# Group-0 boot phase: the transposed-x staging tiles are repacked two halves per slot and split per column chunk

A Trainium2 kernel in Tile, reviewed for correctness before it was run.

## The reference

~~~python
import functools
import jax, jax.numpy as jnp
from jax import lax
import numpy as np
D_MODEL = 1024
BATCH = 1
SEQ = 2048
DEPTH = 1
DEC_BATCH = 8
DEC_SEQ = 4
PAST_LEN = 8192
PAGE_SIZE = 128
HEAD_DIM = 64
N_HEADS = 8
N_KV_HEADS = 2
GROUP = N_HEADS // N_KV_HEADS
ATTN_DIM = N_HEADS * HEAD_DIM
KV_DIM = N_KV_HEADS * HEAD_DIM
WINDOW = 128
BLOCK = WINDOW
ROPE_THETA = 500000.0
ROPE_DIM = HEAD_DIM // 4
CONV_DIM = D_MODEL // 2
CONV_WIDTH = 31
FFN_DIM = -(-8 * D_MODEL // (3 * 256)) * 256
RMS_EPS = 1e-6
LN_EPS = 1e-5
NEG_INF = -1e30
IN_SIZES = (ATTN_DIM, KV_DIM, KV_DIM, CONV_DIM, CONV_DIM, D_MODEL, D_MODEL)
IN_COLS = sum(IN_SIZES)
IN_SPLITS = tuple(int(s) for s in np.cumsum(IN_SIZES)[:-1])
kernel_name = "hybrid_conformer_conv_swa_sink_decoder_step"
def rms_norm(x, g):
    xf = x.astype(jnp.float32)
    y = xf * lax.rsqrt(jnp.mean(xf * xf, axis=-1, keepdims=True) + RMS_EPS)
    return (y * g.astype(jnp.float32)).astype(x.dtype)
def adaln_mods(c, w_ada, b_ada):
    mods = jax.nn.silu(c) @ w_ada + b_ada
    return jnp.split(mods[:, None, :], 6, axis=-1)
def partial_rope(x, pos):
    half = ROPE_DIM // 2
    inv = ROPE_THETA ** (-jnp.arange(0, ROPE_DIM, 2, dtype=jnp.float32) / ROPE_DIM)
    ang = pos[:, None] * inv[None, :]
    cos = jnp.cos(ang)[:, None, :]
    sin = jnp.sin(ang)[:, None, :]
    xf = x.astype(jnp.float32)
    x1 = xf[..., :half]
    x2 = xf[..., half:ROPE_DIM]
    out = jnp.concatenate([x1 * cos - x2 * sin, x2 * cos + x1 * sin, xf[..., ROPE_DIM:]], axis=-1)
    return out.astype(x.dtype)
def sink_softmax(s, mask, sink):
    s = jnp.where(mask, s, NEG_INF)
    m = jnp.maximum(jnp.max(s, axis=-1, keepdims=True), sink)
    p = jnp.exp(s - m)
    den = jnp.sum(p, axis=-1, keepdims=True) + jnp.exp(sink - m)
    return p / den
def project_mixer_inputs(h, w_in, pos):
    B, T, _ = h.shape
    z = h @ w_in
    q, k, v, glu_a, glu_b, g_att, g_conv = jnp.split(z, IN_SPLITS, axis=-1)
    q = partial_rope(q.reshape(B, T, N_HEADS, HEAD_DIM), pos)
    k = partial_rope(k.reshape(B, T, N_KV_HEADS, HEAD_DIM), pos)
    v = v.reshape(B, T, N_KV_HEADS, HEAD_DIM)
    u = glu_a * jax.nn.sigmoid(glu_b)
    return q, k, v, u, g_att, g_conv
def swa_prompt(q, k, v, sinks):
    B, T = q.shape[:2]
    nb = T // BLOCK
    scale = HEAD_DIM ** -0.5
    qb = q.reshape(B, nb, BLOCK, N_KV_HEADS, GROUP, HEAD_DIM)
    pad = jnp.zeros((B, BLOCK, N_KV_HEADS, HEAD_DIM), k.dtype)
    kp = jnp.concatenate([pad, k], axis=1).reshape(B, nb + 1, BLOCK, N_KV_HEADS, HEAD_DIM)
    vp = jnp.concatenate([pad, v], axis=1).reshape(B, nb + 1, BLOCK, N_KV_HEADS, HEAD_DIM)
    kb = jnp.concatenate([kp[:, :-1], kp[:, 1:]], axis=2)
    vb = jnp.concatenate([vp[:, :-1], vp[:, 1:]], axis=2)
    s = jnp.einsum('bnqkgd,bnskd->bnkgqs', qb, kb, preferred_element_type=jnp.float32) * scale
    blk = jnp.arange(nb)[:, None] * BLOCK
    qpos = blk + jnp.arange(BLOCK)[None, :]
    kpos = blk - BLOCK + jnp.arange(2 * BLOCK)[None, :]
    rel = qpos[:, :, None] - kpos[:, None, :]
    mask = (rel >= 0) & (rel < WINDOW) & (kpos[:, None, :] >= 0)
    mask = mask[None, :, None, None]
    sink = sinks.astype(jnp.float32).reshape(1, 1, N_KV_HEADS, GROUP, 1, 1)
    probs = sink_softmax(s, mask, sink)
    o = jnp.einsum('bnkgqs,bnskd->bnqkgd', probs.astype(v.dtype), vb)
    return o.reshape(B, T, ATTN_DIM)
def swa_sample(q, k_new, v_new, k_buf, v_buf, sinks):
    Bd, S = q.shape[:2]
    L = k_buf.shape[1]
    scale = HEAD_DIM ** -0.5
    kc = jnp.concatenate([k_buf, k_new], axis=1)
    vc = jnp.concatenate([v_buf, v_new], axis=1)
    qg = q.reshape(Bd, S, N_KV_HEADS, GROUP, HEAD_DIM)
    s = jnp.einsum('btkgd,bskd->bkgts', qg, kc, preferred_element_type=jnp.float32) * scale
    qpos = PAST_LEN + jnp.arange(S)
    kpos = PAST_LEN - L + jnp.arange(L + S)
    rel = qpos[:, None] - kpos[None, :]
    mask = ((rel >= 0) & (rel < WINDOW))[None, None, None]
    sink = sinks.astype(jnp.float32).reshape(1, N_KV_HEADS, GROUP, 1, 1)
    probs = sink_softmax(s, mask, sink)
    o = jnp.einsum('bkgts,bskd->btkgd', probs.astype(vc.dtype), vc)
    return o.reshape(Bd, S, ATTN_DIM), kc[:, -L:], vc[:, -L:]
def conv_branch(u_hist, conv_w, conv_b, ln_g, ln_b, w_conv_o):
    dw = lax.conv_general_dilated(u_hist, conv_w[:, None, :], window_strides=(1,), padding='VALID',
                                  dimension_numbers=('NWC', 'WIO', 'NWC'),
                                  feature_group_count=CONV_DIM) + conv_b
    df = dw.astype(jnp.float32)
    mu = jnp.mean(df, axis=-1, keepdims=True)
    var = jnp.mean(jnp.square(df - mu), axis=-1, keepdims=True)
    n = ((df - mu) * lax.rsqrt(var + LN_EPS) * ln_g.astype(jnp.float32) + ln_b.astype(jnp.float32)).astype(dw.dtype)
    return jax.nn.silu(n) @ w_conv_o
def merge_branches(a, cv_out, g_att, g_conv, lw):
    a_out = a @ lw['w_attn_o']
    m = jax.nn.sigmoid(g_att) * a_out + jax.nn.sigmoid(g_conv) * cv_out
    return m @ lw['w_out']
def mixer_prompt(h, lw):
    B, T, _ = h.shape
    pos = jnp.arange(T, dtype=jnp.float32)
    q, k, v, u, g_att, g_conv = project_mixer_inputs(h, lw['w_in'], pos)
    a = swa_prompt(q, k, v, lw['sinks'])
    u_hist = jnp.concatenate([jnp.zeros((B, CONV_WIDTH - 1, CONV_DIM), u.dtype), u], axis=1)
    cv_out = conv_branch(u_hist, lw['conv_w'], lw['conv_b'], lw['conv_ln_g'], lw['conv_ln_b'], lw['w_conv_o'])
    out = merge_branches(a, cv_out, g_att, g_conv, lw)
    L = min(WINDOW, T)
    return out, (k[:, -L:], v[:, -L:], u[:, -(CONV_WIDTH - 1):])
def mixer_sample(h, k_buf, v_buf, conv_buf, lw):
    T = h.shape[1]
    pos = PAST_LEN + jnp.arange(T, dtype=jnp.float32)
    q, k, v, u, g_att, g_conv = project_mixer_inputs(h, lw['w_in'], pos)
    a, k_new_buf, v_new_buf = swa_sample(q, k, v, k_buf, v_buf, lw['sinks'])
    u_hist = jnp.concatenate([conv_buf, u], axis=1)
    cv_out = conv_branch(u_hist, lw['conv_w'], lw['conv_b'], lw['conv_ln_g'], lw['conv_ln_b'], lw['w_conv_o'])
    out = merge_branches(a, cv_out, g_att, g_conv, lw)
    return out, (k_new_buf, v_new_buf, u_hist[:, -(CONV_WIDTH - 1):])
def swiglu(h, w_ffn_in, w_ffn_out):
    g, u = jnp.split(h @ w_ffn_in, 2, axis=-1)
    return (jax.nn.silu(g) * u) @ w_ffn_out
def trunk_layer(x, c, lw, mixer):
    sh1, sc1, g1, sh2, sc2, g2 = adaln_mods(c, lw['w_ada'], lw['b_ada'])
    h = rms_norm(x, lw['norm1_g']) * (1 + sc1) + sh1
    m, states = mixer(h)
    x = x + g1 * m
    h2 = rms_norm(x, lw['norm2_g']) * (1 + sc2) + sh2
    x = x + g2 * swiglu(h2, lw['w_ffn_in'], lw['w_ffn_out'])
    return x, states
def setup_inputs(seed: int = 0) -> dict:
    key = jax.random.key(seed)
    ks = jax.random.split(key, 24)
    f32 = jnp.float32
    nrm = lambda k, shape, s: jax.random.normal(k, shape, f32) * s
    win_rows = min(WINDOW, PAST_LEN)
    return {
        'x_prompt': nrm(ks[0], (BATCH, SEQ, D_MODEL), 1.0),
        'x_sample': nrm(ks[1], (DEC_BATCH, DEC_SEQ, D_MODEL), 1.0),
        'state_k_win': nrm(ks[2], (DEPTH, DEC_BATCH, win_rows, N_KV_HEADS, HEAD_DIM), 1.0),
        'state_v_win': nrm(ks[3], (DEPTH, DEC_BATCH, win_rows, N_KV_HEADS, HEAD_DIM), 1.0),
        'state_conv': nrm(ks[4], (DEPTH, DEC_BATCH, CONV_WIDTH - 1, CONV_DIM), 0.5),
        'c_prompt': nrm(ks[5], (BATCH, D_MODEL), 1.0),
        'c_sample': nrm(ks[6], (DEC_BATCH, D_MODEL), 1.0),
        'norm1_g': 1.0 + nrm(ks[7], (DEPTH, D_MODEL), 0.01),
        'norm2_g': 1.0 + nrm(ks[8], (DEPTH, D_MODEL), 0.01),
        'w_ada': nrm(ks[9], (DEPTH, D_MODEL, 6 * D_MODEL), 0.5 * D_MODEL ** -0.5),
        'b_ada': nrm(ks[10], (DEPTH, 6 * D_MODEL), 0.01),
        'w_in': nrm(ks[11], (DEPTH, D_MODEL, IN_COLS), D_MODEL ** -0.5),
        'sinks': nrm(ks[12], (DEPTH, N_HEADS), 1.0),
        'w_attn_o': nrm(ks[13], (DEPTH, ATTN_DIM, D_MODEL), ATTN_DIM ** -0.5),
        'conv_w': nrm(ks[14], (DEPTH, CONV_WIDTH, CONV_DIM), CONV_WIDTH ** -0.5),
        'conv_b': nrm(ks[15], (DEPTH, CONV_DIM), 0.01),
        'conv_ln_g': 1.0 + nrm(ks[16], (DEPTH, CONV_DIM), 0.01),
        'conv_ln_b': nrm(ks[17], (DEPTH, CONV_DIM), 0.01),
        'w_conv_o': nrm(ks[18], (DEPTH, CONV_DIM, D_MODEL), CONV_DIM ** -0.5),
        'w_out': nrm(ks[19], (DEPTH, D_MODEL, D_MODEL), D_MODEL ** -0.5),
        'w_ffn_in': nrm(ks[20], (DEPTH, D_MODEL, 2 * FFN_DIM), D_MODEL ** -0.5),
        'w_ffn_out': nrm(ks[21], (DEPTH, FFN_DIM, D_MODEL), FFN_DIM ** -0.5),
        'final_norm_g': 1.0 + nrm(ks[22], (D_MODEL,), 0.01),
    }
def reference(x_prompt, x_sample, state_k_win, state_v_win, state_conv, c_prompt, c_sample,
              norm1_g, norm2_g, w_ada, b_ada, w_in, sinks, w_attn_o, conv_w, conv_b,
              conv_ln_g, conv_ln_b, w_conv_o, w_out, w_ffn_in, w_ffn_out, final_norm_g):
    xp, xs = x_prompt, x_sample
    kp_l, vp_l, cp_l, ks_l, vs_l, cs_l = [], [], [], [], [], []
    for l in range(DEPTH):
        lw = dict(norm1_g=norm1_g[l], norm2_g=norm2_g[l], w_ada=w_ada[l], b_ada=b_ada[l],
                  w_in=w_in[l], sinks=sinks[l], w_attn_o=w_attn_o[l], conv_w=conv_w[l],
                  conv_b=conv_b[l], conv_ln_g=conv_ln_g[l], conv_ln_b=conv_ln_b[l],
                  w_conv_o=w_conv_o[l], w_out=w_out[l], w_ffn_in=w_ffn_in[l], w_ffn_out=w_ffn_out[l])
        xp, (kp, vp, cp) = trunk_layer(xp, c_prompt, lw, functools.partial(mixer_prompt, lw=lw))
        xs, (ksn, vsn, csn) = trunk_layer(
            xs, c_sample, lw,
            functools.partial(mixer_sample, k_buf=state_k_win[l], v_buf=state_v_win[l],
                              conv_buf=state_conv[l], lw=lw))
        kp_l.append(kp); vp_l.append(vp); cp_l.append(cp)
        ks_l.append(ksn); vs_l.append(vsn); cs_l.append(csn)
    y_prompt = rms_norm(xp, final_norm_g)
    y_sample = rms_norm(xs, final_norm_g)
    k_win_prompt = jnp.stack(kp_l)
    v_win_prompt = jnp.stack(vp_l)
    conv_prompt = jnp.stack(cp_l)
    k_win_sample = jnp.stack(ks_l)
    v_win_sample = jnp.stack(vs_l)
    conv_sample = jnp.stack(cs_l)
    return (y_prompt, y_sample, k_win_prompt, v_win_prompt, conv_prompt, k_win_sample, v_win_sample, conv_sample)
_first_inputs = setup_inputs
def setup_inputs(seed=0):
    import zlib
    import numpy as np
    out = dict(_first_inputs(seed))
    spreads = {}
    factors = {'norm1_g': 5.634,
     'norm2_g': 33.389,
     'b_ada': 4.189,
     'sinks': 52.591,
     'conv_b': 8.0,
     'conv_ln_g': 49.58,
     'conv_ln_b': 53.078,
     'final_norm_g': 31.688}
    for name, (base, spread) in spreads.items():
        noise = np.random.default_rng([zlib.crc32(name.encode()), seed]).standard_normal(out[name].shape)
        drawn = base * np.exp(spread * noise) if base else spread * noise
        out[name] = __import__('jax').numpy.asarray(drawn.astype(out[name].dtype))
    for name, factor in factors.items():
        out[name] = (out[name] * factor).astype(out[name].dtype)
    return out
_narrow_inputs = setup_inputs
def setup_inputs(seed=0):
    out = dict(_narrow_inputs(seed))
    wider = {'norm2_g': 4.67, 'conv_ln_g': 4.67, 'conv_ln_b': 4.57, 'final_norm_g': 6.25}
    for name, times in wider.items():
        mean = out[name].mean()
        out[name] = (mean + times * (out[name] - mean)).astype(out[name].dtype)
    return out
_drawn_inputs = setup_inputs
def setup_inputs(seed=0):
    import zlib
    import numpy as np
    out = dict(_drawn_inputs(seed))
    spreads = {}
    factors = {}
    for name, (base, spread) in spreads.items():
        noise = np.random.default_rng([zlib.crc32(name.encode()), seed]).standard_normal(out[name].shape)
        drawn = base * np.exp(spread * noise) if base else spread * noise
        out[name] = __import__('jax').numpy.asarray(drawn.astype(out[name].dtype))
    for name, factor in factors.items():
        out[name] = (out[name] * factor).astype(out[name].dtype)
    return out
~~~

## The kernel before

This version deadlocked:

~~~text
DeadlockException: Deadlock detected!
Tile junk_591 (needed by I-592, InstActivation from kernel.py::395) is waiting for a slot of tag 's' of pool 'big' (bufs=30); all of that tag's slots are held by hh_342, hh_347, hh_353, hh_359, hh_505, hh_510, hh_516, hh_522, hl_343, hl_348, hl_354, hl_360, hl_506, hl_511, hl_517, hl_523, sg_574, u0_588, xT0_152, xT1_153, xT2_154, xT3_155, xT4_156, xT5_157, xT6_158, xT7_159, xt_404, xt_406, xt_408, xt_410.
Tile pt_627 (needed by I-628, InstMatmult from kernel.py::399) is waiting for a slot of tag 'pt' (without tag= or offset=, a tile's tag is its name) of pool 'ptt' (bufs=2); all of that tag's slots are held by pt_606, pt_620.
If the tiles on a line above must be live at the same time, raise bufs= for their tag or give some of them another tag.
  line 1167, in kernel: with tile.TileContext(nc) as tc:
~~~

Parts that the change does not touch are left out, as marked.

~~~python
from contextlib import ExitStack
import numpy as np
import concourse.bass as bass
import concourse.tile as tile
from concourse import mybir
from concourse._compat import with_exitstack
F32 = mybir.dt.float32
F32R = mybir.dt.float32r
AF = mybir.ActivationFunctionType
ALU = mybir.AluOpType
AX = mybir.AxisListType
D = 1024
T = 2048
NB_S = 8
S_LEN = 4
NS = NB_S * S_LEN
PAST = 8192
HD = 64
WIN = 128
CD = 512
CW = 31
FF = 2816
KD = D // 128
KC = CD // 128
KF = FF // 128
RMS_EPS = 1e-6
LN_EPS = 1e-5
NEG = -1e30
Q0, K0, V0, GA0, GB0, TA0, TC0 = 0, 512, 640, 768, 1280, 1792, 2816
GROUPS = [
# ... lines 31 to 33 left out
SLOT = 1056
VROWS = [("b_ada", 48), ("norm1_g", 8), ("norm2_g", 8), ("conv_b", 4), ("conv_ln_g", 4), ("conv_ln_b", 4)]
def host_constants():
    f = np.float32
    inv = (f(500000.0) ** (-np.arange(0, 16, 2, dtype=f) / f(16))).astype(f)
    pos = np.concatenate([np.arange(T, dtype=f), np.tile(PAST + np.arange(S_LEN, dtype=f), NB_S)]).astype(f)
# ... lines 40 to 66 left out
class Builder:
    def __init__(self, ctx, tc, a, o):
        self.tc, self.nc, self.a, self.o = tc, tc.nc, a, o
        P = bass.MemoryType.PSUM
        self.big = ctx.enter_context(tc.tile_pool(name="big", bufs=30))
        self.tmpp = ctx.enter_context(tc.tile_pool(name="tmpp", bufs=11))
        self.wrp = ctx.enter_context(tc.tile_pool(name="wrp", bufs=3))
        self.wpp = ctx.enter_context(tc.tile_pool(name="wpp", bufs=4))
        self.const = ctx.enter_context(tc.tile_pool(name="const", bufs=1))
        self.small = ctx.enter_context(tc.tile_pool(name="small", bufs=2))
        self.pmm = ctx.enter_context(tc.tile_pool(name="pmm", bufs=4, space=P))
        self.pss = ctx.enter_context(tc.tile_pool(name="pss", bufs=2, space=P))
        self.ptt = ctx.enter_context(tc.tile_pool(name="ptt", bufs=2, space=P))
        self.xT_d = [self.dram(f"xT{g}", (KD, 128, GROUPS[g]["w"])) for g in range(2)]
        self.gate_d = [self.dram(f"gate{g}", (16, 128, GROUPS[g]["w"])) for g in range(2)]
        self.tasks = []
# ... lines 83 to 86 left out
    def dram(self, name, shape):
        return self.nc.dram_tensor(name, shape, F32, kind="Internal").ap()
    def slot(self, name, w=SLOT, dt=F32):
        return self.big.tile([128, w], dt, tag="s", name=name)
    def tmp(self, name, w=512, dt=F32):
        return self.tmpp.tile([128, w], dt, tag="tmp", name=name)
    def mm(self):
        return self.pmm.tile([128, 512], F32, tag="mm", name="mm")
    def ps(self):
        return self.pss.tile([128, 512], F32, tag="ps", name="ps")
    def pt(self):
        return self.ptt.tile([128, 512], F32, tag="pt", name="pt")
    def add_unit(self, key, fill):
        self.plan.append((key, fill))
    def w_dma(self):
# ... lines 102 to 104 left out
        else:
            raw = self.wrp.tile([128, 1024], F32, tag="wr", name="wr")
        self.plan[i][1](raw)
        self.raws.append(raw)
    def w_conv(self):
        i = len(self.units)
        raw = self.raws[i]
        hi = self.wpp.tile([128, 1024], F32R, tag="wh", name="wh")
        lo = self.wpp.tile([128, 1024], F32R, tag="wl", name="wl")
        self.nc.scalar.activation(out=hi, in_=raw, func=AF.Copy)
        eng = self.nc.vector if i < self.n_boot else self.nc.gpsimd
        eng.tensor_tensor(out=lo, in0=raw, in1=hi.bitcast(F32), op=ALU.subtract)
        self.raws[i] = None
# ... lines 118 to 126 left out
    def w_next(self, key):
# ... lines 128 to 130 left out
        if i >= self.n_boot - 4:
            self.w_prefetch(i + 3, i + 5)
        else:
            self.w_prefetch(i + 3, min(i + 9, max(self.n_boot, i + 5)))
        u = self.units[i]
        self.units[i] = None
        return u
    def build_plan(self):
# ... lines 139 to 189 left out
        for g in range(2):
# ... lines 191 to 207 left out
            for key in self.ffn_order():
                if key[0] == "G1":
                    f = key[1]
                    self.add_unit(("fg", g, f), cols(ffi, f * 128))
                    self.add_unit(("fu", g, f), cols(ffi, FF + f * 128))
                else:
                    for f in (2 * key[1], 2 * key[1] + 1):
                        self.add_unit(("fo", g, f), rows(ffo, f * 128))
# ... lines 216 to 269 left out
    def params(self):
# ... lines 271 to 275 left out
        self.ident = c.tile([128, 128], F32, name="ident")
        nc.sync.dma_start(out=self.ident, in_=a["ident"])
        self.ones = c.tile([128, 128], F32, name="ones")
        nc.vector.memset(self.ones, 1.0)
        self.mean_d = c.tile([128, 1], F32, name="mean_d")
        nc.vector.memset(self.mean_d, 1.0 / D)
        self.mean_c = c.tile([128, 1], F32, name="mean_c")
        nc.vector.memset(self.mean_c, 1.0 / CD)
        self.mhalf = c.tile([128, 1], F32, name="mhalf")
        nc.vector.memset(self.mhalf, -0.5)
        ps = self.pt()
        for k in range(KD):
            nc.tensor.transpose(ps[:, k * 9:k * 9 + 9], crow[:9, k * 128:k * 128 + 128], self.ident[:9, :9])
        cT = c.tile([128, KD, 9], F32, name="cT")
        nc.scalar.activation(out=cT.rearrange("p k b -> p (k b)"), in_=ps[:, :72], func=AF.Silu)
        self.cs2 = c.tile([128, KD, 18], F32R, name="cs2")
        nc.vector.tensor_copy(self.cs2[:, :, :9], cT)
        nc.vector.tensor_tensor(out=self.cs2[:, :, 9:], in0=cT, in1=self.cs2[:, :, :9].bitcast(F32), op=ALU.subtract)
        self.mods = {n: c.tile([128, KD, 9], F32, name=f"mod_{n}") for n in self.MODN}
    def params_vec(self):
# ... lines 296 to 298 left out
        self.vec = c.tile([128, 76], F32, name="vec")
# ... lines 300 to 307 left out
    def params2(self):
        nc, a, c = self.nc, self.a, self.const
        self.cw = c.tile([128, KC, CW], F32, name="cw")
# ... lines 311 to 316 left out
        self.sink = c.tile([128, 8], F32, name="sink")
        nc.sync.dma_start(out=self.sink, in_=a["sinks"][0].partition_broadcast(128))
        self.mask = c.tile([128, 256], F32, name="mask")
        nc.sync.dma_start(out=self.mask, in_=a["mask"][0])
        self.sink_s = c.tile([128, 2], F32, name="sink_s")
# ... lines 322 to 325 left out
        self.kg = c.tile([128, 128 + SLOT], F32, name="kg")
        nc.vector.memset(self.kg[:, :128], 0.0)
        self.uh = c.tile([128, KC, CW - 1], F32, name="uh")
        nc.vector.memset(self.uh, 0.0)
        self.us = c.tile([128, KC, NS], F32, name="us")
        self.vz = []
        for i in range(3):
            t = c.tile([128, 2, 3, 64], F32R, name=f"vz{i}")
# ... lines 334 to 338 left out
    MODN = ("B1", "A1", "G1", "B2", "A2", "G2")
    def ada_unit(self, q, u):
# ... lines 341 to 346 left out
        for k in range(2):
            c = self.cs2[:, 2 * u + k, :]
            nc.tensor.matmul(ps[:18], c, wh[:, k], start=(u == 0 and k == 0), stop=False)
            nc.tensor.matmul(ps[:18], c, wl[:, k], start=False, stop=(u == 3 and k == 1))
        if u < 3:
            return
        row = self.tmp("arow")
        nc.vector.tensor_copy(row[:18], ps[:18])
        pt = self.pt()
        for i in range(4):
            nc.tensor.transpose(pt[:, i * 18:i * 18 + 18], row[:18, i * 128:i * 128 + 128], self.ident[:18, :18])
        n, f0 = self.MODN[q // 2], (q % 2) * 4
        dst = self.mods[n][:, f0:f0 + 4]
        p3 = pt[:, :72].rearrange("p (f b) -> p f b", f=4)
        r = self.voff["b_ada"] + q * 4
        nc.vector.tensor_tensor(out=dst, in0=p3[:, :, 9:], in1=self.vec[:, r:r + 4].unsqueeze(2).to_broadcast([128, 4, 9]), op=ALU.add)
        nc.vector.tensor_tensor(out=dst, in0=p3[:, :, :9], in1=dst, op=ALU.add)
        if n[0] == "A":
            r = self.voff["norm%s_g" % n[1]] + f0
            nc.vector.scalar_tensor_tensor(out=dst, in0=dst, scalar=1.0, in1=self.vec[:, r:r + 4].unsqueeze(2).to_broadcast([128, 4, 9]),
                                           op0=ALU.add, op1=ALU.mult)
    def ada_next(self):
        while self.used < len(self.plan) and self.plan[self.used][0][0] == "ada":
            self.ada_unit(*self.plan[self.used][0][1:])
    def tok_tiles(self, g, c0, cw):
        out = []
        c = c0
        while c < c0 + cw:
            w = min(128, c0 + cw - c)
            out.append((c, w))
            c += w
        return out
    def x_cols(self, g, c0, w):
        if c0 >= 1024:
            return self.a["x_sample"].rearrange("b t d -> (b t) d")[c0 - 1024:c0 - 1024 + w]
        t0 = GROUPS[g]["t0"] + c0
        return self.a["x_prompt"][0, t0:t0 + w]
    def x_load(self, g, c0, cw):
        out = []
        for c, w in self.tok_tiles(g, c0, cw):
            xt = self.slot("xt", 1024)
            self.nc.sync.dma_start(out=xt[:w], in_=self.x_cols(g, c, w))
            out.append((c, w, xt))
        return out
    def x_block(self, g, c0, cw, tiles, ss, keep):
        nc = self.nc
        for c, w, xt in tiles:
            junk = self.slot("junk", 1024)
            nc.scalar.activation(out=junk[:w], in_=xt[:w], func=AF.Square, accum_out=ss[:w, c // 128:c // 128 + 1])
        for f in range(KD):
            ps = self.pt()
            for c, w, xt in tiles:
                nc.tensor.transpose(ps[:, c - c0:c - c0 + w], xt[:w, f * 128:f * 128 + 128], self.ident[:w, :w])
            dst = keep[f][:, c0:c0 + cw] if keep is not None else self.tmp("xst")[:, :cw]
            if f % 2:
                nc.scalar.activation(out=dst, in_=ps[:, :cw], func=AF.Copy)
            else:
                nc.vector.tensor_copy(dst, ps[:, :cw])
            nc.sync.dma_start(out=self.xT_d[g][f][:, c0:c0 + cw], in_=dst)
            yield 300
    def x_rstd(self, ss, t0, n):
        s = ss[:, t0:t0 + n]
        self.nc.vector.tensor_scalar(out=s, in0=s, scalar1=1.0 / D, scalar2=RMS_EPS, op0=ALU.mult, op1=ALU.add)
        self.nc.gpsimd.tensor_tensor(out=s, in0=s, in1=self.mhalf.to_broadcast([128, n]), op=ALU.pow)
    def x_second(self):
        ss = self.ss1
        for c0, cw in [(i * 256, 256) for i in range(4)] + [(1024, NS)]:
            tiles = self.x_load(1, c0, cw)
            yield 0
            yield from self.x_block(1, c0, cw, tiles, ss, None)
        self.x_rstd(ss, 0, 9)
    def bcast_rows(self, r, t0, toks):
        nc = self.nc
        n = len(toks)
        dg = self.tmp("dg")
        full = sum(1 for _, w in toks if w == 128)
        ps = self.ps()
        if full:
            nc.vector.tensor_tensor(out=dg.rearrange("p (t q) -> p t q", q=128)[:, :full],
                                    in0=self.ident.unsqueeze(1).to_broadcast([128, full, 128]),
                                    in1=r[:, t0:t0 + full].unsqueeze(2).to_broadcast([128, full, 128]), op=ALU.mult)
            nc.tensor.matmul(ps[:, :full * 128], self.ones, dg[:, :full * 128], start=True, stop=True)
        if full < n:
            w = toks[-1][1]
            o = full * 128
            nc.vector.tensor_scalar(out=dg[:w, o:o + w], in0=self.ident[:w, :w], scalar1=r[:w, t0 + full:t0 + full + 1],
                                    scalar2=None, op0=ALU.mult)
            nc.tensor.matmul(ps[:, o:o + w], self.ones[:w, :], dg[:w, o:o + w], start=True, stop=True)
        return ps
    def modulate(self, g, x, rb, A, B, f, c0, cw, hi, lo):
        nc = self.nc
        pw, smp = self.sample_cols(g, c0, cw)
        t = self.tmp("t")
        nc.vector.scalar_tensor_tensor(out=t[:, :pw], in0=x[:, :pw], scalar=self.mods[A][:, f, 0:1], in1=rb[:, :pw],
                                       op0=ALU.mult, op1=ALU.mult)
        bias = self.mods[B][:, f, 0:1]
        nc.scalar.activation(out=hi[:, c0:c0 + pw], in_=t[:, :pw], func=AF.Identity, bias=bias)
        if smp:
            ts = self.bview(t[:, pw:cw])
            nc.vector.tensor_tensor(out=t[:, pw:cw], in0=x[:, pw:cw], in1=rb[:, pw:cw], op=ALU.mult)
            nc.vector.tensor_tensor(out=ts, in0=ts, in1=self.bvec(self.mods[A], f), op=ALU.mult)
            nc.vector.tensor_tensor(out=ts, in0=ts, in1=self.bvec(self.mods[B], f), op=ALU.add)
            nc.scalar.activation(out=hi[:, c0 + pw:c0 + cw], in_=t[:, pw:cw], func=AF.Copy)
        def low():
            nc.vector.scalar_tensor_tensor(out=lo[:, c0:c0 + pw], in0=t[:, :pw], scalar=bias, in1=hi[:, c0:c0 + pw].bitcast(F32),
                                           op0=ALU.add, op1=ALU.subtract)
            if smp:
                nc.vector.tensor_tensor(out=lo[:, c0 + pw:c0 + cw], in0=t[:, pw:cw], in1=hi[:, c0 + pw:c0 + cw].bitcast(F32),
                                        op=ALU.subtract)
        if self.low is not None:
            self.low()
        self.low = low
    def flush_low(self):
        if self.low is not None:
            self.low()
            self.low = None
    def h_chunk(self, g, keep, rb, c0, cw, fs=range(KD)):
        for f in fs:
            if self.h[f] is None:
                self.h[f] = (self.slot("hh", dt=F32R), self.slot("hl", dt=F32R))
            if keep is None:
                xx = self.tmp("xx")
                self.nc.sync.dma_start(out=xx[:, :cw], in_=self.xT_d[g][f][:, c0:c0 + cw])
                xv = xx[:, :cw]
            else:
                xv = keep[f][:, c0:c0 + cw]
            self.modulate(g, xv, rb, "A1", "B1", f, c0, cw, *self.h[f])
            yield 1300
        self.flush_low()
    def h_second(self):
        nc = self.nc
        self.h = [None] * KD
        for c0, cw in GROUPS[1]["chunks"]:
            toks = [(c, min(128 - c % 128, c0 + cw - c)) for c in range(c0, c0 + cw) if c == c0 or c % 128 == 0]
            ps = self.ps()
            for c, w in toks:
                p0 = c % 128
                dg = self.tmp("dg")
                nc.vector.tensor_scalar(out=dg[:, :w], in0=self.ident[:, p0:p0 + w], scalar1=self.ss1[:, c // 128:c // 128 + 1],
                                        scalar2=None, op0=ALU.mult)
                nc.tensor.matmul(ps[:, c - c0:c - c0 + w], self.ones, dg[:, :w], start=True, stop=True)
            yield 500
            yield from self.h_chunk(1, None, ps, c0, cw)
    def gemm_chunks(self, unit, act, g, evac):
        for c0, cw in GROUPS[g]["chunks"]:
            ps = self.gemm_tile(unit, act, c0, cw)
            evac(ps, c0, cw)
            self.pump(24 * cw / 2.4)
        if g == 0:
            self.ada_next()
    def in_evac(self, key):
        nc = self.nc
        kind, g, i = key
        W = GROUPS[g]["w"]
        if kind == "gb":
            sg = self.sg = self.slot("sg")
            def evac(ps, c0, cw):
                nc.scalar.activation(out=sg[:, c0:c0 + cw], in_=ps[:, :cw], func=AF.Sigmoid)
        elif kind == "ga":
            sg = self.sg
            u = self.u[i] = self.slot(f"u{i}", CW - 1 + 1024)
            nc.vector.tensor_copy(u[:, :CW - 1], self.uh[:, i])
            def evac(ps, c0, cw):
                pw, smp = self.sample_cols(g, c0, cw)
                nc.vector.tensor_tensor(out=u[:, CW - 1 + c0:CW - 1 + c0 + pw], in0=ps[:, :pw], in1=sg[:, c0:c0 + pw], op=ALU.mult)
                if smp:
                    nc.vector.tensor_tensor(out=self.us[:, i], in0=ps[:, pw:cw], in1=sg[:, c0 + pw:c0 + cw], op=ALU.mult)
        elif kind in "kvq":
            if kind == "k":
                self.cs = [self.slot("cosT"), self.slot("sinT")]
                t0 = GROUPS[g]["t0"]
                for s in range(2):
                    nc.sync.dma_start(out=self.cs[s][:, :W], in_=self.a["cs"][s][:, t0:t0 + W])
                self.sw = [self.slot(f"sw{s}") for s in range(2)]
                for s in self.sw:
                    nc.gpsimd.memset(s, 0.0)
                if g == 1:
                    nc.scalar.activation(out=self.kg[:, :128], in_=self.kg[:, 1024:1152], func=AF.Copy)
                dst = self.kg[:, 128:128 + W]
            elif kind == "v":
                dst = self.vT = self.slot("vT")
            else:
                dst = self.slot(f"q{i}")
                self.q.append(dst)
            def evac(ps, c0, cw):
                nc.scalar.activation(out=dst[:, c0:c0 + cw], in_=ps[:, :cw], func=AF.Copy)
        else:
            def evac(ps, c0, cw):
                st = self.tmp("gst")
                nc.scalar.activation(out=st[:, :cw], in_=ps[:, :cw], func=AF.Copy)
                nc.sync.dma_start(out=self.gate_d[g][i][:, c0:c0 + cw], in_=st[:, :cw])
        return evac
    def in_done(self, key):
        nc = self.nc
        kind, g, i = key
        W = GROUPS[g]["w"]
        if kind == "ga":
            if g == 0:
                nc.vector.tensor_copy(self.uh[:, i], self.u[i][:, 1024:1024 + CW - 1])
            else:
                ps = self.pt()
                st = self.tmp("cst", 128)
                nc.tensor.transpose(ps[:CW - 1, :128], self.u[i][:, 1024:1024 + CW - 1], self.ident)
                nc.vector.tensor_copy(st[:CW - 1], ps[:CW - 1, :128])
# ... lines 551 to 562 left out
    def mixer_in(self, g, skip=0):
        self.boot_state(g) if not skip else None
        for key in self.in_order(g)[skip:]:
            wu = self.w_next(key)
# ... lines 567 to 580 left out
    def hist_load(self):
        nc = self.nc
        hist = [self.slot(f"hist{i}", 2 * NB_S * 34).rearrange("p (i b t) -> p i b t", i=2, b=NB_S) for i in range(2)]
        for r in range(2):
            raw = self.tmp("hraw")
            nc.sync.dma_start(out=raw[:120], in_=self.a["state_conv"][0, r * 4:r * 4 + 4].rearrange("b t c -> (b t) c"))
            ps = self.pt()
# ... lines 588 to 595 left out
    def conv_state_out(self):
        nc, o = self.nc, self.o
        ps = self.pt()
        for i in range(KC):
            nc.tensor.transpose(ps[:NS, i * 128:i * 128 + 128], self.us[:, i], self.ident)
        st = self.tmp("cst")
        nc.vector.tensor_copy(st[:NS], ps[:NS])
        for b in range(NB_S):
            nc.sync.dma_start(out=o["conv_sample"][0, b, CW - 1 - S_LEN:], in_=st[b * S_LEN:(b + 1) * S_LEN])
        nc.sync.dma_start(out=o["conv_sample"][0, :, :CW - 1 - S_LEN], in_=self.a["state_conv"][0, :, S_LEN:])
    def conv_gen(self, g):
# ... lines 607 to 609 left out
        for i in range(KC):
            d = self.slot(f"dw{i}")
            dw.append(d)
            while self.u[i] is None:
                yield 10 ** 6
            for w in range(CW):
                src = self.u[i][:, w:w + 1024]
                cw = self.cw[:, i, w:w + 1]
                if w == 0:
                    nc.vector.tensor_scalar(out=d[:, :1024], in0=src, scalar1=cw, scalar2=self.v("conv_b", i), op0=ALU.mult, op1=ALU.add)
                else:
                    nc.vector.scalar_tensor_tensor(out=d[:, :1024], in0=src, scalar=cw, in1=d[:, :1024], op0=ALU.mult, op1=ALU.add)
                yield 1200
            self.u[i] = None
        if g == 1:
            hist = self.hist_load()
            for i in range(KC):
                ds = self.bview(dw[i][:, 1024:])
                for w in range(CW):
                    src = hist[i // 2][:, i % 2, :, w:w + S_LEN]
                    cw = self.cw[:, i, w:w + 1]
                    if w == 0:
                        nc.vector.tensor_scalar(out=ds, in0=src, scalar1=cw, scalar2=self.v("conv_b", i), op0=ALU.mult, op1=ALU.add)
                    else:
                        nc.vector.scalar_tensor_tensor(out=ds, in0=src, scalar=cw, in1=ds, op0=ALU.mult, op1=ALU.add)
                    yield 100
# ... lines 636 to 642 left out
        for c0, cw in chunks:
# ... lines 644 to 652 left out
            for i in range(1, KC):
                sq = self.tmp("csq")
                nc.scalar.activation(out=sq[:, :cw], in_=dw[i][:, s], func=AF.Square)
                nc.vector.tensor_tensor(out=sm[:, s], in0=sm[:, s], in1=sq[:, :cw], op=ALU.add)
# ... lines 657 to 665 left out
        self.cv = []
        while self.h is not None:
            yield 10 ** 6
        for i in range(KC):
# ... lines 670 to 672 left out
    def rstd_bcast(self, g, sm, c0, cw, ones, eps):
# ... lines 674 to 677 left out
        vs = self.small.tile([128, 4], F32, tag="vs", name="vs")
# ... lines 679 to 697 left out
    def v_block(self, g, n, i):
# ... lines 699 to 702 left out
        if g == 1 and n == 7:
            st = self.tmp("vst", 128)
            nc.vector.tensor_copy(st, ps[:, :128])
            nc.sync.dma_start(out=self.o["v_win_prompt"][0, 0].rearrange("t v d -> t (v d)"), in_=st)
    def attn_scores(self, n, kv, mask):
        nc = self.nc
        r = slice(kv * 64, kv * 64 + 64)
        mx = self.small.tile([128, 4], F32, tag="mx", name="mx")
        es = self.small.tile([128, 4], F32, tag="es", name="es")
        den = self.small.tile([128, 4], F32, tag="den", name="den")
        P = []
        for jp in range(2):
            ps = self.ps()
            p = self.tmp("p")
            P += [p[:, :256], p[:, 256:]]
            for e in range(2):
# ... lines 719 to 739 left out
    def attn_transpose(self, st):
        nc = self.nc
        out = []
        for s in range(2):
            ps = self.pt()
            for j in range(4):
                nc.tensor.transpose(ps[:, j * 128:j * 128 + 128], st[0][j][:, s * 128:s * 128 + 128], self.ident)
            hi, lo = self.tmp("pth", dt=F32R), self.tmp("ptl", dt=F32R)
            nc.scalar.activation(out=hi, in_=ps, func=AF.Copy)
            nc.vector.tensor_tensor(out=lo, in0=ps, in1=hi.bitcast(F32), op=ALU.subtract)
# ... lines 750 to 759 left out
    def attn_gen(self, g):
        nc = self.nc
        if g == 1:
            ps = self.pt()
            nc.tensor.transpose(ps[:, :128], self.kg[:, 1024:1152], self.ident)
            st = self.tmp("kst", 128)
            nc.vector.tensor_copy(st, ps[:, :128])
            nc.sync.dma_start(out=self.o["k_win_prompt"][0, 0].rearrange("t v d -> t (v d)"), in_=st)
            yield 0
        tail = None
        for n in range(8):
# ... lines 771 to 773 left out
            if bi == 0:
                mask = self.tmp("mask0", 256)
                nc.sync.dma_start(out=mask, in_=self.a["mask"][1])
            s0 = self.attn_scores(n, 0, mask)
# ... lines 778 to 804 left out
        W = GROUPS[g]["w"]
# ... lines 806 to 810 left out
    def sample_attn(self):
        nc, a, o = self.nc, self.a, self.o
        kn = self.slot("kn", 1024)
        nc.sync.dma_start(out=kn.rearrange("p (b c) -> p b c", b=NB_S), in_=a["state_k_win"][0].rearrange("b s v d -> s b (v d)"))
        qs = self.tmp("qs", 128)
        for j in range(4):
            nc.vector.tensor_copy(qs[:, j * 32:j * 32 + 32], self.q[j][:, 1024:1056])
# ... lines 818 to 828 left out
        for name, src in (("k", self.kg[:, 1152:1184]), ("v", self.vT[:, 1024:1056])):
            ps = self.pt()
            nc.tensor.transpose(ps[:NS, :128], src, self.ident)
            st = self.small.tile([NS, 128], F32, tag=name + "new", name=name + "new", bufs=1)
            nc.vector.tensor_copy(st, ps[:NS, :128])
            dst = o[f"{name}_win_sample"][0].rearrange("b s v d -> b s (v d)")
            for b in range(NB_S):
                nc.sync.dma_start(out=dst[b, WIN - S_LEN:], in_=st[b * S_LEN:(b + 1) * S_LEN])
            nc.sync.dma_start(out=dst[:, :WIN - S_LEN], in_=a[f"state_{name}_win"][0].rearrange("b s v d -> b s (v d)")[:, S_LEN:])
        vnew = st
        yield 0
        acc = self.mm()
        for kv in range(2):
            r = slice(kv * 64, kv * 64 + 64)
            sc = self.slot("sc")
            mx = self.small.tile([128, 8], F32, tag="smx", name="smx", bufs=1)
            for i, (c0, cw) in enumerate(((0, 512), (512, 512), (1024, NS))):
                mask = self.tmp("smask")
                nc.sync.dma_start(out=mask[:, :cw], in_=a["smask"][:, c0:c0 + cw])
                ps = self.ps()
                rhs = kb[r, c0:c0 + cw] if c0 < 1024 else self.kg[r, 1152:1184]
                nc.tensor.matmul(ps[:, :cw], qs[r, :], rhs, start=True, stop=True)
                nc.vector.tensor_tensor_reduce(out=sc[:, c0:c0 + cw], in0=ps[:, :cw], in1=mask[:, :cw],
# ... lines 852 to 863 left out
            for part in range(3):
                nb, w = (4, 128) if part < 2 else (1, NS)
                vh, vl = self.tmp("vh", nb * 128, F32R), self.tmp("vl", nb * 128, F32R)
                for t in (vh, vl):
                    nc.gpsimd.memset(t.bitcast(F32), 0.0)
                h3, l3 = (t.rearrange("p (b c) -> p b c", b=nb)[:w, :, r] for t in (vh, vl))
                if part < 2:
                    v3 = vn.rearrange("p (b c) -> p b c", b=NB_S)[:, part * 4:part * 4 + 4, r]
                else:
                    v3 = vnew.rearrange("p (b c) -> p b c", b=1)[:, :, r]
                nc.scalar.activation(out=h3, in_=v3, func=AF.Copy)
                nc.vector.tensor_tensor(out=l3, in0=v3, in1=h3.bitcast(F32), op=ALU.subtract)
                ps = self.pt()
                hi, lo = self.tmp("pth", dt=F32R), self.tmp("ptl", dt=F32R)
                for b in range(nb):
                    c = (part * 4 + b) * 128
# ... lines 880 to 900 left out
    def gate_load(self, g, m):
        t = self.slot("gl")
        W = GROUPS[g]["w"]
        self.nc.sync.dma_start(out=t[:, :W], in_=self.gate_d[g][m])
        return t
    def mixer_out(self, g):
# ... lines 907 to 961 left out
        for m in range(8):
# ... lines 963 to 967 left out
            for c0, cw in chunks:
# ... lines 969 to 971 left out
                if m == 0:
                    nc.scalar.activation(out=self.sq[:, s], in_=x2[:, s], func=AF.Square)
                else:
                    q = self.tmp("sqt")
                    nc.scalar.activation(out=q[:, :cw], in_=x2[:, s], func=AF.Square)
                    nc.vector.tensor_tensor(out=self.sq[:, s], in0=self.sq[:, s], in1=q[:, :cw], op=ALU.add)
                self.pump(24 * cw / 2.4)
    def residual(self, g, ps, x2, Gn, m, c0, cw):
# ... lines 980 to 983 left out
        if smp:
            t = self.small.tile([128, NS], F32, tag="rs", name="rs")
            nc.vector.tensor_tensor(out=self.bview(t), in0=self.bview(ps[:, pw:cw]), in1=self.bvec(self.mods[Gn], m), op=ALU.mult)
            nc.vector.tensor_tensor(out=x2[:, c0 + pw:c0 + cw], in0=x2[:, c0 + pw:c0 + cw], in1=t, op=ALU.add)
    def norm2(self, g):
        nc = self.nc
        h = [(self.slot("h2h", dt=F32R), self.slot("h2l", dt=F32R)) for _ in range(KD)]
        for c0, cw in GROUPS[g]["chunks"]:
            rb = self.rstd_bcast(g, self.sq, c0, cw, self.mean_d, RMS_EPS)
            for f in range(KD):
                self.modulate(g, self.x2[f][:, c0:c0 + cw], rb, "A2", "B2", f, c0, cw, *h[f])
            self.flush_low()
        self.sq = None
        return h
    def ffn(self, g, tail):
# ... lines 999 to 1003 left out
        for step, key in enumerate(order):
            if key[0] == "G1":
# ... lines 1006 to 1008 left out
                for c0, cw in chunks:
                    ps = self.gemm_tile(wg, h, c0, cw)
                    sg = self.tmp("fsg")
                    nc.scalar.activation(out=sg[:, :cw], in_=ps[:, :cw], func=AF.Silu)
                    sgs.append(sg)
# ... lines 1014 to 1017 left out
                for i, (c0, cw) in enumerate(chunks):
# ... lines 1019 to 1023 left out
                    self.pump(24 * cw / 2.4)
            else:
                p = key[1]
                last = step == len(order) - 1
                if last:
                    h = None
                    if g == 0:
                        self.bg.append(self.h_second())
                    self.gf = self.slot("gf", 1024)
                    nc.sync.dma_start(out=self.gf, in_=self.a["final_norm_g"].partition_broadcast(128))
                fs = (2 * p, 2 * p + 1)
                ws = [self.w_next(("fo", g, f)) for f in fs]
                for c0, cw in chunks:
                    for m in range(8):
                        ps = self.mm()
                        s = slice(m * 128, m * 128 + 128)
                        self.gemm(ps, cw, [(w[0][:, s], w[1][:, s], act[f][0][:, c0:c0 + cw], act[f][1][:, c0:c0 + cw])
                                           for f, w in zip(fs, ws)])
                        self.residual(g, ps, self.x2[m], "G2", m, c0, cw)
                        self.pump(6 * cw / 2.4)
                    if last:
                        self.tasks.append(self.final(g, c0, cw, self.x2))
                for f in fs:
                    del act[f]
    def final(self, g, c0, cw, x2):
        nc = self.nc
        for c, w in self.tok_tiles(g, c0, cw):
            pa, pb = self.ps(), self.pt()
            ss = self.small.tile([128, 2], F32, tag="fs", name="fs")
            y = self.slot("y", 1024)
            for i, ps in enumerate((pa, pb)):
                for f in range(4):
                    nc.tensor.transpose(ps[:w, f * 128:f * 128 + 128], x2[i * 4 + f][:, c:c + w], self.ident)
                nc.scalar.activation(out=y[:w, i * 512:i * 512 + 512], in_=ps[:w], func=AF.Square, accum_out=ss[:w, i:i + 1])
            nc.vector.tensor_tensor(out=ss[:w, 0:1], in0=ss[:w, 0:1], in1=ss[:w, 1:2], op=ALU.add)
            nc.vector.tensor_scalar(out=ss[:w, 0:1], in0=ss[:w, 0:1], scalar1=1.0 / D, scalar2=RMS_EPS, op0=ALU.mult, op1=ALU.add)
            nc.gpsimd.tensor_tensor(out=ss[:w, 0:1], in0=ss[:w, 0:1], in1=self.mhalf[:w], op=ALU.pow)
            for i, ps in enumerate((pa, pb)):
                nc.vector.scalar_tensor_tensor(out=y[:w, i * 512:i * 512 + 512], in0=ps[:w], scalar=ss[:w, 0:1],
                                               in1=self.gf[:w, i * 512:i * 512 + 512], op0=ALU.mult, op1=ALU.mult)
            if c >= 1024:
                nc.sync.dma_start(out=self.o["y_sample"].rearrange("b t d -> (b t) d")[c - 1024:c - 1024 + w], in_=y[:w])
            elif c + w > 1024:
                k = 1024 - c
                nc.sync.dma_start(out=self.o["y_prompt"][0, GROUPS[g]["t0"] + c:GROUPS[g]["t0"] + 1024], in_=y[:k])
                nc.sync.dma_start(out=self.o["y_sample"].rearrange("b t d -> (b t) d"), in_=y[k:w])
            else:
                t0 = GROUPS[g]["t0"] + c
                nc.sync.dma_start(out=self.o["y_prompt"][0, t0:t0 + w], in_=y[:w])
            yield 0
    def program(self):
        nc = self.nc
        self.build_plan()
        self.low = None
        self.params()
        chunks = GROUPS[0]["chunks"]
        x0 = self.x_load(0, *chunks[0])
        self.w_prefetch(0, 8)
        self.params_vec()
        keep = [self.slot(f"xT{f}", 1024) for f in range(KD)]
        ss0 = self.const.tile([128, 9], F32, name="ss0")
        self.ss1 = self.const.tile([128, 9], F32, name="ss1")
        nc.vector.memset(self.ss1, 1.0)
        self.run(self.x_block(0, *chunks[0], x0, ss0, keep))
        self.x_rstd(ss0, 0, 4)
        rb = self.bcast_rows(ss0, 0, self.tok_tiles(0, 0, 512))
        self.h = [None] * KD
        order = self.in_order(0)
        self.boot_state(0)
        self.ada_next()
        c0, cw = chunks[0]
        self.run(self.h_chunk(0, keep, rb, c0, cw, range(4)))
        wu = [self.w_next(k) for k in order[:2]]
        pss = []
        def part(unit, ps, k0, c0, cw):
            wh, wl = (t.rearrange("p (k m) -> p k m", k=8) for t in unit)
            for k in range(k0, k0 + 4):
                xh, xl = (t[:, c0:c0 + cw] for t in self.h[k])
                nc.tensor.matmul(ps[:, :cw], wh[:, k], xh, start=(k == 0), stop=False)
                nc.tensor.matmul(ps[:, :cw], wh[:, k], xl, start=False, stop=False)
                nc.tensor.matmul(ps[:, :cw], wl[:, k], xh, start=False, stop=(k == 7))
        for u in wu:
            pss.append(self.mm())
            part(u, pss[-1], 0, c0, cw)
        x1 = self.x_load(0, *chunks[1])
        self.ada_next()
        self.run(self.h_chunk(0, keep, rb, c0, cw, range(4, 8)))
        rb = None
        self.params2()
        evs = []
        for key, u, ps in zip(order, wu, pss):
            part(u, ps, 4, c0, cw)
            evs.append(self.in_evac(key))
            evs[-1](ps, c0, cw)
        self.run(self.x_block(0, *chunks[1], x1, ss0, keep))
        self.x_rstd(ss0, 4, 4)
        rb = self.bcast_rows(ss0, 4, self.tok_tiles(0, 512, 512))
        c0, cw = chunks[1]
        self.run(self.h_chunk(0, keep, rb, c0, cw))
        rb = keep = None
        for key, u, ev in zip(order, wu, evs):
            ps = self.gemm_tile(u, self.h, c0, cw)
            ev(ps, c0, cw)
            self.in_done(key)
        self.bg.insert(0, self.x_second())
        for g in range(2):
            self.mixer_in(g, 2 if g == 0 else 0)
            self.mixer_out(g)
            self.ffn(g, None)
            if g == 0:
                while self.bg:
                    self.pump(4000)
        self.drain()
@with_exitstack
def trunk_kernel(ctx: ExitStack, tc: tile.TileContext, a, o):
    b = Builder(ctx, tc, a, o)
    with tc.manual_schedule():
        b.program()
_INS = ["x_prompt", "x_sample", "state_k_win", "state_v_win", "state_conv", "c_prompt", "c_sample", "norm1_g", "norm2_g",
        "w_ada", "b_ada", "w_in", "sinks", "w_attn_o", "conv_w", "conv_b", "conv_ln_g", "conv_ln_b", "w_conv_o", "w_out",
        "w_ffn_in", "w_ffn_out", "final_norm_g"]
_SQUEEZE = {"w_ada", "w_in", "w_attn_o", "w_conv_o", "w_out", "w_ffn_in", "w_ffn_out"}
_OUTS = [
    ("y_prompt", (1, T, D)), ("y_sample", (NB_S, S_LEN, D)),
    ("k_win_prompt", (1, 1, WIN, 2, HD)), ("v_win_prompt", (1, 1, WIN, 2, HD)), ("conv_prompt", (1, 1, CW - 1, CD)),
    ("k_win_sample", (1, NB_S, WIN, 2, HD)), ("v_win_sample", (1, NB_S, WIN, 2, HD)), ("conv_sample", (1, NB_S, CW - 1, CD)),
]
def kernel(**inputs):
    import concourse.bacc as bacc
    from concourse.bass_utils import run_bass_kernel_spmd
    nc = bacc.Bacc("TRN2", target_bir_lowering=False, num_devices=1)
    arrays, a, o = {}, {}, {}
    for name in _INS:
        x = np.ascontiguousarray(inputs[name])
        if name in _SQUEEZE:
            x = x[0]
        arrays[f"in_{name}"] = x
        a[name] = nc.dram_tensor(f"in_{name}", x.shape, mybir.dt.from_np(x.dtype), kind="ExternalInput").ap()
    for name, x in host_constants().items():
        arrays[f"const_{name}"] = x
        a[name] = nc.dram_tensor(f"const_{name}", x.shape, F32, kind="ExternalInput").ap()
    for name, shape in _OUTS:
        o[name] = nc.dram_tensor(f"out_{name}", shape, F32, kind="ExternalOutput").ap()
# ... lines 1167 to 1171 left out
~~~

## The change

The boot phase ran out of slots in the 30-slot `big` pool because eight full-width `xT` tiles stayed live across both 512-column chunks of group 0. The new version packs two 512-column feature blocks into each 1024-wide tile, so one chunk needs four slots. It takes a fresh set of four for the second chunk, so the first set can retire once the first chunk has been modulated. `x_block` and `h_chunk` now use `keep[f]` directly as a chunk-local view.

~~~diff
--- before.py
+++ after.py
@@ -396,9 +396,9 @@
         for f in range(KD):
             ps = self.pt()
             for c, w, xt in tiles:
                 nc.tensor.transpose(ps[:, c - c0:c - c0 + w], xt[:w, f * 128:f * 128 + 128], self.ident[:w, :w])
-            dst = keep[f][:, c0:c0 + cw] if keep is not None else self.tmp("xst")[:, :cw]
+            dst = keep[f] if keep is not None else self.tmp("xst")[:, :cw]
             if f % 2:
                 nc.scalar.activation(out=dst, in_=ps[:, :cw], func=AF.Copy)
             else:
                 nc.vector.tensor_copy(dst, ps[:, :cw])
@@ -468,9 +468,9 @@
                 xx = self.tmp("xx")
                 self.nc.sync.dma_start(out=xx[:, :cw], in_=self.xT_d[g][f][:, c0:c0 + cw])
                 xv = xx[:, :cw]
             else:
-                xv = keep[f][:, c0:c0 + cw]
+                xv = keep[f]
             self.modulate(g, xv, rb, "A1", "B1", f, c0, cw, *self.h[f])
             yield 1300
         self.flush_low()
     def h_second(self):
@@ -1079,9 +1079,12 @@
         chunks = GROUPS[0]["chunks"]
         x0 = self.x_load(0, *chunks[0])
         self.w_prefetch(0, 8)
         self.params_vec()
-        keep = [self.slot(f"xT{f}", 1024) for f in range(KD)]
+        def halves():
+            pair = [self.slot(f"xT{f}", 1024) for f in range(KD // 2)]
+            return [p[:, e:e + 512] for p in pair for e in (0, 512)]
+        keep = halves()
         ss0 = self.const.tile([128, 9], F32, name="ss0")
         self.ss1 = self.const.tile([128, 9], F32, name="ss1")
         nc.vector.memset(self.ss1, 1.0)
         self.run(self.x_block(0, *chunks[0], x0, ss0, keep))
@@ -1108,8 +1111,9 @@
         x1 = self.x_load(0, *chunks[1])
         self.ada_next()
         self.run(self.h_chunk(0, keep, rb, c0, cw, range(4, 8)))
         rb = None
+        keep = halves()
         self.params2()
         evs = []
         for key, u, ps in zip(order, wu, pss):
             part(u, ps, 4, c0, cw)
~~~

## The check

The check is the build for the chip, then a run in the instruction-level simulator with its race detector on. The run must end, and the outputs must be finite and agree with the reference within bounds. The ways it can end:

A. it passes
B. a data race: two accesses to the same memory (SBUF, PSUM or DRAM) that nothing orders, a PSUM bank conflict among them
C. a semaphore race: a wait that different increments can meet, or an increment or clear that is not ordered with a wait and can change what the wait sees
D. deadlock or hang: instructions wait on each other for ever, whether the build finds the cycle, the simulator stops, or the run times out
E. NaN or inf turns up in an output or on the way
F. wrong values: finite, but they differ from the reference by more than the check allows
G. a read of memory that was never written or still holds another tile's data, or an access out of bounds
H. the build refuses the kernel: no space, an operand or instruction that the hardware rules do not allow, or a check of the builder such as low-precision accumulation
I. the chip stops the program with an error

## The review, before the run

**Slots of tag `s` (30), the highest risk.** The deadlock report lists 16 `hh`/`hl`, `sg`, `u0`, eight `xT` and four `xt` of `x1`. That is 30, with `junk` as the thirty-first.

The first `keep` set is now accessed only by `x_block(0, *chunks[0], …)`, its stores to `xT_d`, and the `modulate` calls of the two chunk-0 `h_chunk` runs. The deferred `low()` reads `t`, `hi` and `bias`, not `x`, so it does not extend that life. All these accesses precede the second `x_block`, so the four old slots come back without needing anything later.

At the second `x_block` the live set is 16 + `sg` + `u0` + 4 `xt` = 22. Four `junk` tiles and four new `xT` tiles bring it to at most 30. Each `junk` has only its own Square activation as accessor, so it retires at once. Even if `junk` is granted first while the old `keep` is still held (26 + 4), the old set then drains and the new set gets its slots. There is no cycle.

Earlier points hold four slots fewer than before. The old schedule already reached this place, so nothing in front of it becomes tighter.

**Release rule.** `x0` is still bound in `program`, yet its `xt` tiles are absent from the held list. Release therefore follows the last accessor, not the Python reference. Dropping `pair` inside `halves()` and keeping only slices is harmless. `P += [p[:, :256], p[:, 256:]]` and the rearranged `hist` already do the same.

**Indices.** `halves()` yields (pair 0, 0), (pair 0, 512), (pair 1, 0) and so on: eight views of 512 columns in order of `f`. The calls `tok_tiles(0, 0, 512)` and `tok_tiles(0, 512, 512)` show both chunks are 512 wide, so `dst = keep[f]` matches `ps[:, :cw]`. `h_chunk` passes the same view, and `modulate` slices it locally with `x[:, :pw]`. Only the destinations `hi`, `lo` and `xT_d` use `c0`. Both sides dropped the `c0` offset together. `x_second` and `h_second` pass `None` and are untouched.

**Sharing one tile between engines.** Even `f` is written by VectorE into columns 0–511, odd `f` by ScalarE into 512–1023. The byte ranges are disjoint. Every element read was written by that chunk's own copy.

**PSUM.** The two `pss` accumulations stay open across `ada_next` and the second half of `h_chunk`. Each `mm` tile is a full bank, so another group's start cannot clear their written bits, which the Trainium skill's PSUM page describes as per bank and quadrant. Two of these plus one ada tile fit in four. `pt` stalled earlier only because ScalarE was blocked behind `junk`.

**Boot GEMM order.** `flush_low` ends each `h_chunk`, so `lo` exists before `part`. `params2` sets `uh` to zero before `in_evac` for `ga` copies it. `gb` is evacuated before `ga` for each chunk.

**Least trust: the part after boot that the deadlocked build never scheduled, `mixer_in(0, 2)` with `x_second` in the background.** Once all `u` exist, conv holds `u_i..u_3` and `dw_0..dw_i`, always five slots. If the `gb`/`ga` pairs come first, as their first pair does, then with h (16), cos/sin/sw (4), `vT` and four `q` the total is 16 + 5 + 9 = 30, exactly full. `x_second` costs 5 × 8 × 300 = 12000 of pump budget, and each 512-column chunk calls `pump` with 5120. If the pump serves the front of `bg` first, it finishes within about two units, well before the `q` tiles. The two unpumped boot units delay conv but leave the sum at five. The full `in_order`, `pump` and LayerNorm slots are not shown, so a second shortage cannot be excluded.

**Numerics and space.** The arithmetic and pool sizes do not change.

Chances: A 77%, B 2%, C 1%, D 12%, E 1%, F 3%, G 2%, H 2%, I 0%.

Forecast: A

## The result

The version passed the check.

## Why

**What the earlier run decides.** The version before stopped at `junk_591`, with all 30 slots held: 16 `hh`/`hl`, `sg`, `u0`, eight `xT` and four `xt`.

The trip can be counted. Starting from `junk_591`, each of the four tiles of `x1` takes two numbers (591–598). Each trip of the `f` loop then takes seven: one `pt`, four transposes, one copy, one store. That gives 599 for f = 0, 606 for f = 1, 613 for f = 2, 620 for f = 3 and 627 for f = 4. So the wait is at the first `junk` of the chunk-1 `x_block`. The held `pt_606` and `pt_620` are odd trips, which ScalarE evacuates.

**The old cycle.** In code order the eight `xT` were first written in chunk 0, before this `junk`. Their last accessors, the chunk-1 copies and stores and the `h_chunk` of chunk 1, came after it. ScalarE waited at `junk`, so the odd copies behind it did not run. Both `pt` slots stayed held, TensorE stopped at f = 4, and the `xT` and `xt` tiles could not retire.

**What the change moves.** `keep = halves()` after the chunk-0 `h_chunk` gives chunk 1 its own tiles. Every accessor of the first set (copies, `xT_d` stores, `modulate` reads) now stands before `junk` in code order, so none depends on it. The deferred `low()` reads `t`, `hi` and `bias`, not `x`, and does not prolong the set.

The packing also lowers the count. With the first set still held there are 16 + 2 + 4 + 4 = 26, which leaves room for four `junk`. After it retires, 22 + 4 `junk` + 4 new `xT` makes 30. Either number fits.

**Indices.** `dst = keep[f]` and `xv = keep[f]` both became chunk-local. Chunk 0 has `c0` = 0 and would hide a mismatch. Had `[:, c0:c0 + cw]` stayed on the reader alone, chunk 1 would have sliced 512:1024 out of a 512-column view (not run). The order of the views does not matter, since writer and reader use the same `keep[f]`.

**Two engines on one tile.** `for e in (0, 512)` puts the even `f` (VectorE) and the odd `f` (ScalarE) in disjoint columns. Offsets closer than 512 would have let one copy overwrite part of its neighbour (not run). Each half is written whole before `modulate` reads it.

**Not touched.** `x_second` and `h_second` pass `None`. The arithmetic, pool sizes and PSUM tiles are the same.

**What stays open.** By the count, giving chunk 1 a fresh set of eight unpacked tiles might also have broken the cycle, because the old set would retire before `junk`. Packing four tiles and reusing them for both chunks would also fit at 26 + 4. Neither was run, so the evidence does not show whether either half of the change would have been enough alone. From `mixer_in(0, 2)` onward the slot counts rest on left-out lines, and only the pass shows that they suffice.

## On a chip

The pass does not show speed or the exact rounding on a chip. The Trainium skill's page "ScalarE: Activation LUTs" says that functions such as Silu and Sigmoid come from fitted tables that are not exact in fp32, and nothing shown says how closely the simulator follows those tables. By the code, the change adds no instruction: the same copies, stores and reads of the staging tiles go to other SBUF columns.

## The review in hindsight

The forecast was right. The deciding step was to ask which accesses the first `keep` set still has, and to find that "All these accesses precede the second `x_block`". That turns the old circular wait into a plain one. The two counts, 26 + 4 and 22 + 4 + 4, then close the slot question at that `junk`.

Reading the held list to learn the release rule was also sound. The `xt` tiles of `x0` are missing from it although `x0` is still bound.

Two points could have been firmer. The claim that "`pt` stalled earlier only because ScalarE was blocked behind `junk`" was stated without working. The tile numbers support it, since `pt_606` and `pt_620` are the f = 1 and f = 3 trips, which ScalarE evacuates. The review also did not separate the effect of packing from that of splitting by chunk.

The 12% kept for a second shortage rested on `in_order`, `pump` and the LayerNorm slots, which are left out above, so it was fair caution.

## What to carry to other kernels

When a deadlock report lists the holders of a tag, find the last accessor of each one and see whether it stands before or after the waiter in code order. A holder whose last use comes after the waiter can close a cycle; one whose uses all come before it can drain, unless those uses are themselves blocked. When a tile is split by chunk, check that writer and reader change their column offset together, and test this on the second chunk, since offset zero hides a mismatch. Count the slots both with the old set still held and after it has retired.
